# A change to a kernel

A Trainium2 kernel in raw Bass. Each change is traced through the code before it is run; then its result is given, and at the end why.

## The inputs

From the reference program:

~~~python
D_MODEL = 1024
BATCH = 1
SEQ = 512
DEPTH = 2
HEAD_DIM = 64
N_HEADS_A = 8
N_HEADS_B = 8
N_KV_HEADS_B = 2
DILATED_BRANCHES = ((128, 1), (512, 4), (2048, 16))
WINDOW_B = 128
REL_BUCKETS = 32
REL_MAX_DIST = 1024
N_REL_HEADS = N_HEADS_A + N_HEADS_B
D_ATTN_IN = (3 * N_HEADS_A + N_HEADS_B + 2 * N_KV_HEADS_B) * HEAD_DIM
D_ATTN_OUT = (N_HEADS_A + N_HEADS_B) * HEAD_DIM
RWKV_HEAD = 64
RWKV_HEADS = D_MODEL // RWKV_HEAD
DECAY_LORA = 64
AAA_LORA = 64
GATE_LORA = 128
D_FF = 4 * D_MODEL
N_ATTN_LAYERS = (DEPTH + 1) // 2
N_RWKV_LAYERS = DEPTH // 2
NORM_EPS = 1e-6
GN_EPS = 64e-5
NEG_INF = -1e30
F32 = jnp.float32
DEPTH_2 = 1
PLE_DIM = 256
S5_WIDTH = 512
S5_GROUP = 16
S5_GROUPS = S5_WIDTH // S5_GROUP
S5_STATE = 64
S5_DT_MIN = 1e-3
S5_DT_MAX = 1e-1
LRU_WIDTH = 1280
LRU_HEADS = 10
LRU_HEAD_DIM = LRU_WIDTH // LRU_HEADS
LRU_C = 8.0
CONV_WIDTH = 4
IN_COLS = 2 * S5_WIDTH + 2 * LRU_WIDTH + 2 * D_MODEL
_drawn_inputs = setup_inputs
def setup_inputs(seed=0):
    out = dict(first_inputs(seed))
    for name, value in second_inputs(seed + 1).items():
        if name != "x":
            out[name + "_2"] = value
    return out
def setup_inputs(seed=0):
    import zlib
    import numpy as np
    out = dict(_drawn_inputs(seed))
    spreads = {}
    factors = {'attn_sink': 8.0,
     'rk_gn_b': 4.613,
     'rk_w1': 5.709,
     'rk_w2': 6.013,
     's5_a_re_2': 64.0,
     's5_a_im_2': 37.576,
     's5_log_dt_2': 45.056,
     's5_b_re_2': 52.864,
     's5_b_im_2': 54.632,
     's5_c_re_2': 52.768,
     's5_c_im_2': 51.952,
     'conv_b_2': 5.697,
     'lru_b_a_2': 44.761,
     'lru_b_x_2': 8.0,
     'g_post_2': 2.849}
    for name, (base, spread) in spreads.items():
        noise = np.random.default_rng([zlib.crc32(name.encode()), seed]).standard_normal(out[name].shape)
        drawn = base * np.exp(spread * noise) if base else spread * noise
        out[name] = __import__('jax').numpy.asarray(drawn.astype(out[name].dtype))
    for name, factor in factors.items():
        out[name] = (out[name] * factor).astype(out[name].dtype)
    return out
~~~

## The kernel

This version passes the check below. Parts that the changes do not touch are left out, as marked.

~~~python
from contextlib import ExitStack
import numpy as np
import concourse.bass as bass
from concourse import mybir
P = 128
SEQ = 512
D = 1024
DT = D // P
FF = 4 * D
FT = FF // P
HEAD = 64
NORM_EPS = 1e-6
# ... lines 13 to 15 left out
UPB = 8
RING = 4
AHEAD = 2
# ... lines 19 to 21 left out
LEVELS = 6
S5W, S5G, S5N = 512, 32, 64
ST = S5G * S5N // P
XT = S5W // P
LRUW = 1280
LT = LRUW // P
CONV = 4
PLE = 256
TWO_PI = 6.283185
PI_BELOW = 3.1415925
ROUND = 1.5 * 2.0 ** 23
ROUND12 = 1.5 * 2.0 ** 11
TURN_PARTS = [6.28125, 0.0019350051879882812, 3.01991598196e-07]
DECAY = float(np.exp(-0.5))
SINK_W = 3 * P + SEQ
SINK_AT = 4
PAD = SEQ + 2
LPAD = SEQ + CONV - 1
F32 = mybir.dt.float32
F32R = mybir.dt.float32r
ALU = mybir.AluOpType
ACT = mybir.ActivationFunctionType
AX = mybir.AxisListType
DENSE = [
    ("qk", 13, DT), ("v", 5, DT), ("attn_out", DT, DT),
    ("up0a", FT // 2, DT), ("down0a", DT, FT // 2), ("up0b", FT // 2, DT), ("down0b", DT, FT // 2),
    ("r", DT, DT), ("lora_w", 1, DT), ("k", DT, DT), ("lora_a", 1, DT), ("lora_g", 2, DT), ("rv", DT, DT), ("o", DT, DT),
    ("up1a", FT // 2, DT), ("down1a", DT, FT // 2), ("up1b", FT // 2, DT), ("down1b", DT, FT // 2),
    ("w_in", 2 * XT + 2 * LT + 2 * DT, DT), ("lru", 2 * LT, 1), ("glu", 2 * XT, XT), ("w_bs", DT, XT), ("w_bl", DT, LT), ("w_out", DT, DT), ("ple", DT, PLE // P), ("gate", DT, DT),
# ... lines 51 to 57 stand in the diff
    for name, n, k in DENSE:
        first_block[name], first_tile[name] = len(last_tile), tile
        units = n * k
        for b in range(-(-units // UPB)):
            last = min(units, (b + 1) * UPB) - 1
            if b < LED.get(name, 0) - 1:
                lead_count[len(last_tile)] = len(lead_count) + 1
            last_tile.append(tile + last // k + 1)
            split += name in SPLIT
            split_count.append(split)
        tile += n
    return first_block, first_tile, last_tile, split_count, lead_count
FIRST_BLOCK, FIRST_TILE, LAST_TILE, SPLIT_COUNT, LEAD_COUNT = plan()
SHAPE = {name: (n, k) for name, n, k in DENSE}
NBLOCKS = len(LAST_TILE)
IN_TILES = ([("s5x", x) for x in range(XT)] + [("lrux", x) for x in range(LT)] + [("gs", x) for x in range(DT)]
            + [("gl", x) for x in range(DT)] + [("s5g", x) for x in range(XT)] + [("lrug", x) for x in range(LT)])
IN_COLUMN = {"s5x": 0, "s5g": XT, "lrux": 2 * XT, "lrug": 2 * XT + LT, "gs": 2 * XT + 2 * LT, "gl": 2 * XT + 2 * LT + DT}
FOLDED = (2, 6)
JOINED = (3, 7)
# ... lines 78 to 83 stand in the diff
LOW_BY_VECTOR += [FIRST_BLOCK["gate"] + b for b in range(2)]
LOW_BY_VECTOR += [FIRST_BLOCK["r"] + b for b in range(2, DT)] + [FIRST_BLOCK["k"] + b for b in range(4)]
LOW_BY_VECTOR += [FIRST_BLOCK["w_in"] + b for b in range(2, 4)]
def normed_before(n):
    return DT * (n - sum(f < n for f in FOLDED))
def means_before(n):
    return sum(1 if f in FOLDED else 6 if f in JOINED else 0 if f - 1 in JOINED else 2 if f % 2 else DT for f in range(n))
def crossed_sum(x):
    return 4 * x - 2 if x else 1
def added_sums(x):
    return 4 * x + 1
def summed(n):
    return DT - 1 if n in FOLDED else crossed_sum(DT - 1) + 1 if n in JOINED else DT - 2 if n % 2 else 0
def sums_before(n):
    return sum(summed(f) for f in range(n))
BLOCKS = SEQ // P
GATED = 2 * DT + XT + LT
S5_PAIRS = ST // 2
def s5_in_after(p):
    return XT + 3 * p
def s5_out_after(p):
    return XT + 4 + 3 * p
COLS = {}
_at = 0
for _name, _n in [("norm_g", 8 * DT), ("mu_prev", 6 * DT), ("mu_next", 6 * DT), ("k_k", DT), ("k_a", DT),
                  ("r_k", DT), ("gn_w", DT), ("gn_b", DT), ("w0", 2 * DT), ("a0", 2 * DT), ("g_pre", DT),
                  ("g_post", DT), ("a_re", ST), ("a_im", ST), ("log_dt", ST), ("s5_d", XT),
                  ("conv_w", CONV * LT), ("conv_b", LT), ("b_a", LT), ("b_x", LT), ("lam", LT),
# ... lines 112 to 162 left out
def program(nc, t, out):
    ctx = ExitStack()
    with ctx:
# ... lines 166 to 174 left out
        ring = sb("ring", RING * BLOCK)
        ring_lo = rounded("ring_lo", ring, RING * BLOCK)
        ring_hi = ctx.enter_context(nc.sbuf_tensor("ring_hi", [P, RING * BLOCK], F32R))
        h = sb("h", DT * SEQ)
        u = sb("u", DT * PAD)
        u_lo = rounded("u_lo", u, DT * PAD)
        cols = sb("cols", NCOLS)
        consts = sb("consts", NCONST)
        sq = sb("sq", 2 * SEQ)
        spare = sb("spare", SEQ)
        small = sb("small", 64)
        der = sb("der", 6 * DT + DT + 8 * ST + 2 * LT)
        s5c = sb("s5c", ST * 2 * 32)
        arena = sb("arena", ARENA)
        ps = ctx.enter_context(nc.psum_tensor("ps", [P, 8 * SEQ], F32))
        lines_dram = nc.dram_tensor("bias_lines", [16, 2 * SEQ], F32)
        tables_dram = nc.dram_tensor("s5_tables", [ST, P, 2 * SEQ], F32)
        top = [0]
        def take(width):
            a = arena[:, top[0]:top[0] + width]
            top[0] += width
            assert top[0] <= ARENA, top[0]
            return a
        def take_rounded(name, width):
            take(width)
            return rounded(name, arena, width, top[0] - width)
        def take_parts(name, width):
            value, low = take(width), rounded(name + "_lo", arena, width, top[0] - width)
            return value, low, take_rounded(name + "_hi", width)
# ... lines 204 to 210 stand in the diff
            return u[:, bass.ds(i * PAD + 1 + shift, SEQ)]
        def u_lo_tile(i):
            return u_lo[:, bass.ds(i * PAD + 1, SEQ)]
        def col(name, i=0):
            return cols[:, bass.ds(COLS[name] + i, 1)]
        def const(name, i=0, width=P):
            return consts[:, CONSTS[name] + i * width:CONSTS[name] + (i + 1) * width]
        def square_tile(n, x):
            if n in FOLDED:
                return tile(wbuf, x)
            return u_tile(x) if n % 2 else sq[:, x % 2 * SEQ:(x % 2 + 1) * SEQ]
        def root(n):
            at = 32 if n in JOINED else 57 if n - 1 in JOINED else 48
            return small[:, at:at + BLOCKS]
        def root_inverse(n):
            at = 44 if n - 1 in JOINED else 52
            return small[:, at:at + BLOCKS]
        joined_square = small[:, 12:12 + BLOCKS]
        def spread_bank(n):
            return bank(7 if n - 1 in JOINED else 6)
        def joined_tile(c, x):
            return (u_tile(x), sq[:, min(x, 1) * SEQ:(min(x, 1) + 1) * SEQ], tile(by_gain, x))[c]
        def joined_mean(c):
            return bank(5)[:, (c - 1) * BLOCKS:c * BLOCKS] if c else bank(7)[:, 0:BLOCKS]
        def of_head(a, e):
            return a[e * HEAD:(e + 1) * HEAD, :]
        def chunks(a):
            return a.rearrange("p (c s) -> p c s", c=NCH)
# ... lines 239 to 251 left out
        wbuf = take(DT * SEQ)
# ... lines 253 to 260 left out
        pt_sb = [wbuf[:, n * SEQ:(n + 1) * SEQ] for n in range(4)]
# ... lines 262 to 269 left out
        tmp0 = bias0 + ST * 128
        top[0] = stage0
        mid, mid_lo, mid_hi = take_parts("mid", FT // 2 * SEQ)
        by_gain = take(DT * SEQ)
        mlp_u_hi = rounded("mlp_u_hi", arena, DT * SEQ, top[0] - DT * SEQ)
        relu = [take(SEQ) for _ in range(2)]
        turn_a, turn_b = [take(SEQ) for _ in range(2)], [take(SEQ) for _ in range(2)]
        turn_cs = [take(2 * SEQ) for _ in range(2)]
        top[0] = stage0
        rT = wbuf
        y_lo = rounded("y_lo", arena, DT * SEQ)
        k_mix_hi = rounded("k_mix_hi", arena, DT * SEQ, top[0])
        y_hi = rounded("y_hi", arena, DT * SEQ, top[0])
        kk = take(DT * SEQ)
        kTr = take(DT * SEQ)
        r_mix_hi = rounded("r_mix_hi", arena, DT * SEQ, top[0])
        vTr = take(DT * SEQ)
        lo_w, lo_a = take(SEQ), take(SEQ)
        lo_g = [take(SEQ) for _ in range(2)]
        lora2 = take(6 * P)
        pair0 = top[0]
        r_mix_lo = rounded("r_mix_lo", arena, DT * SEQ, top[0])
        k_mix_lo = rounded("k_mix_lo", arena, DT * SEQ, top[0] + DT * SEQ)
        mix_r, mix_k = [take(DT * SEQ) for _ in range(2)]
        mixes = [mix_r, kTr, mix_k, mix_r, vTr, mix_k]
        mix_parts = {0: (r_mix_hi, r_mix_lo), 2: (k_mix_hi, k_mix_lo)}
        top[0] = pair0
        ring_hi_values = rounded("ring_hi_values", ring_hi, RING * BLOCK, dtype=F32)
        of_u, of_ring, of_ring_hi = [[b[:, n * SEQ:(n + 1) * SEQ] for n in range(RING * BLOCK // SEQ)]
                                     for b in (u, ring, ring_hi_values)]
        over_mixes = [take(SEQ) for _ in range(2 * DT)]
        beside = [take(SEQ) for _ in range((ARENA - top[0]) // SEQ - 1)] + [spare[:, :]]
        FEATURES = ["al", "ro", "ka", "be", "kd", "g"]
        homes = [of_u + of_ring_hi[4:], of_ring_hi[0:4] + over_mixes[0:8]]
        feats = [[{name: home[6 * d + n] for n, name in enumerate(FEATURES)} for d in range(2)] for home in homes]
        R = [{"T": over_mixes[12 + d], "L": of_ring[4 + d], "X": of_ring[6 + d], "TT": of_ring[d]} for d in range(2)]
        o_sb, dev = beside[2:4], beside[4:6]
        joined = [arena[:, pair0 + (8 + 2 * d) * SEQ:pair0 + (10 + 2 * d) * SEQ].rearrange("p (n s) -> p n s", n=2)
                  for d in range(2)]
        for d in range(2):
            R[d]["Ma"], R[d]["alT"] = over_mixes[8 + 2 * d], over_mixes[9 + 2 * d]
            R[d]["M0"], R[d]["M1"] = [over_mixes[14:16], beside[0:2]][d]
            R[d]["Q"], R[d]["step"], R[d]["S"] = R[d]["Ma"], R[d]["alT"], R[d]["T"]
        v_u = [[sq[:, e * SEQ:(e + 1) * SEQ] for e in range(2)], of_ring[2:4]]
        p_end = [[take(NCH) for _ in range(2)] for _ in range(2)]
        def over_pairs(body):
            def of_pair(i):
                return (lambda per, c=0: i * per + c) if 0 <= i < DT else None
            for i in range(DT):
                body(i % 2, of_pair(i), of_pair(i - 1), of_pair(i + 1))
        def pair_tile(buf, n):
            return buf[:, bass.ds(n(SEQ), SEQ)]
        def pair_col(name, n, d=0):
            return cols[:, bass.ds(n(1, COLS[name] + d * DT), 1)]
        top[0] = stage0
        in_u_hi = rounded("in_u_hi", arena, DT * SEQ)
        s5x = take(XT * SEQ)
        gs_lo = rounded("gs_lo", arena, DT * SEQ, top[0])
        gs = take(DT * SEQ)
        gl = take(DT * SEQ)
        late = arena[:, top[0]:top[0] + DT * SEQ]
        lrux = take(LT * LPAD)
        take(-LT * LPAD % 8)
        s5_at = top[0]
# ... lines 334 to 347 left out
        rate = [tile(wbuf, n) for n in range(DT)] + [sq[:, n * SEQ:(n + 1) * SEQ] for n in range(2)]
# ... lines 349 to 373 left out
        y_ready, y_taken = sem("y_ready"), sem("y_taken")
# ... lines 375 to 377 left out
        def _(sp):
# ... lines 379 to 447 left out
            b0, t0 = FIRST_BLOCK["w_in"], FIRST_TILE["w_in"]
# ... lines 449 to 475 left out
        def _(pe):
            def dense(name, rhs, steps=1, rhs_ready=None, after=None, lead=None, midway=None):
# ... lines 478 to 480 left out
                wide = LED.get(name, 0)
                def product(i, j, x):
# ... lines 483 to 493 left out
                    y = out_bank(name, j)
# ... lines 495 to 507 left out
                def step(i):
                    first = 0
                    if lead is not None:
                        first = wide or LEAD
                        for x in range(k):
                            lead(x)
                            for j in range(first):
                                if x == 0 and j < LEAD:
# ... lines 516 to 544 left out
            def mean_columns(squares, first, last, out=bank(7)):
                for b in range(BLOCKS):
                    mm = nc.tensor.matmul(out[:, b:b + 1], squares[:, b * P:(b + 1) * P], const("mean", 0, 1),
                                          start=first and b == 0, stop=last and b == BLOCKS - 1)
# ... lines 549 to 710 left out
            first, last = (lambda per, c=0: c), (lambda per, c=0: (DT - 1) * per + c)
# ... lines 712 to 750 left out
            def each_scored(d, F):
                for c in range(NCH):
                    for e in range(2):
                        rows, crossed, at = slice(e * HEAD, (e + 1) * HEAD), slice((1 - e) * HEAD, (2 - e) * HEAD), slice(c * CH, (c + 1) * CH)
                        chain = nc.tensor.matmul(B[d][crossed, at], F["al"][rows, at], F["be"][rows, at], start=True, stop=True)
                        if c == NCH - 1 and e == 1:
                            chain.then_inc(sem("scores_ready"), 1)
                        direct = nc.tensor.matmul(C[d][rows, at], F["ka"][rows, at], F["al"][rows, at], start=True, stop=True)
                direct.then_inc(sem("scores_ready"), 1)
            def each_turned_al(d, F, v=None):
                for c in range(NCH):
                    for e in range(2):
# ... lines 763 to 767 left out
                        mm = nc.tensor.matmul(A[d][crossed, at], F["al"][rows, at], const("eye", 0, CH)[rows, :], start=True, stop=True)
# ... lines 769 to 779 left out
            def each_stacked(outs, F, b, whole=True):
                for c in range(NCH):
                    at = slice(c * CH, (c + 1) * CH)
                    for name, crossed in (("ka", False), ("be", True)):
# ... lines 784 to 796 left out
            def out_variances(n):
                for d in range(2):
                    pe.wait_ge(sem("o_squared"), n(2, d + 1))
                    nc.tensor.matmul(O[d], const("head_sum"), dev[d], start=True, stop=True
                                     ).then_inc(sem("var_ready"), 1)
            def pair(parity, n, prev, nxt):
                F = feats[parity]
                def bonus_quarter(x, q):
# ... lines 805 to 808 left out
                    for e in range(2):
                        rows = slice(e * HEAD, (e + 1) * HEAD)
                        mm = nc.tensor.matmul(C[x][rows, at], const("head_sum")[rows, rows], F[x]["kd"][rows, at], start=True, stop=True)
                    if q == 3:
                        mm.then_inc(sem("bonus_ready"), 1)
                if prev:
                    pe.wait_ge(sem("bonus_done"), prev(2, 2))
# ... lines 816 to 825 left out
                for l in range(1, LEVELS):
# ... lines 827 to 839 left out
                    for d in range(2):
# ... lines 841 to 854 left out
                        if prev and l == 1 and d == 1:
                            pe.wait_ge(sem("v_turned"), n(1, 1))
                            out_variances(prev)
                        if l == 3:
# ... lines 859 to 866 left out
                            each_stacked([C[d], O[d]], F[d], F[d]["ro"]).then_inc(sem("scores_ready"), 1)
# ... lines 868 to 878 left out
                def states_added(d):
                    for j in range(NCH - 1):
                        _, at = of_step(j, d)
                        for e in range(2):
                            mm = nc.tensor.matmul(B[d][e * HEAD:(e + 1) * HEAD, at], F[d][("ka", "be")[e]][:, at], v_u[d][e][:, at],
# ... lines 884 to 891 left out
                def state_outputs(j, d):
                    _, at = of_step(j, d)
                    for e in range(2):
                        rows = slice(e * HEAD, (e + 1) * HEAD)
                        mm = nc.tensor.matmul(O[d][rows, at], R[d]["S"][rows, at], F[d]["ro"][rows, at],
# ... lines 897 to 906 left out
                def step_matrices(d):
                    for j in range(1, NCH - 1):
                        _, at = of_step(j, d)
                        for e in range(2):
                            rows, crossed = slice(e * HEAD, (e + 1) * HEAD), slice((1 - e) * HEAD, (2 - e) * HEAD)
                            mm = nc.tensor.matmul(C[d][rows, at], R[d]["Q"][crossed, at], F[d][("ka", "be")[e]][crossed, at],
# ... lines 913 to 932 left out
                pe.wait_ge(sem("v_copied"), n(2, 2))
                states_added(1)
                if nxt:
                    pe.wait_ge(sem("z_taken"), nxt(6, 6))
                for d in range(2):
                    own_outputs(d)
                for j in range(1, NCH):
                    for d in range(2):
                        _, at = of_step(j, d)
                        pe.wait_ge(sem("state_ready"), n(14, 2 * (j - 1) + d + 1))
                        if j == NCH - 1:
                            continue
                        if j == 1:
                            pe.wait_ge(sem("inner_added"), n(6, 3 + d))
                        for e in range(2):
                            rows = slice(e * HEAD, (e + 1) * HEAD)
                            mm = nc.tensor.matmul(B[d][rows, at], R[d]["step"][rows, at], R[d]["S"][rows, at],
                                                  start=False, stop=True, skip_group_check=True)
                        mm.then_inc(sem("s_ready_rw"), 1)
                    if j == 1:
                        read_by_outputs(1)
                    for d in range(2):
                        if j == 2:
                            pe.wait_ge(sem("inner_added"), n(6, 5 + d))
                        if j > 1:
                            state_outputs(j - 1, d)
                    if j < 5:
                        bonus_quarter((j - 1) // 2, 2 * ((j - 1) % 2))
                        bonus_quarter((j - 1) // 2, 2 * ((j - 1) % 2) + 1)
# ... lines 962 to 969 stand in the diff
            mean_square(5, DT - 1)
            unit_products(2)
            spread_root(5)
            unit_products(16)
            mlp(1, 6)
            def s5_in(p):
                if p == 0:
                    pe.wait_ge(sem("s5b_landed"), 16)
                else:
                    pe.wait_ge(sem("s5_in_taken"), 4 * p)
                pe.wait_ge(y_taken, FIRST_TILE["w_in"] + max(p // 2 + 1, LED["w_in"]))
                for x in range(2):
                    for j in (2 * p, 2 * p + 1):
                        m, rows = j // 4, slice(j % 4 * 32, j % 4 * 32 + 32)
                        mm = nc.tensor.matmul(bank(2 + 2 * (j % 2) + x), s5b[rows, (2 * m + x) * P:(2 * m + x + 1) * P],
                                              tile(s5x, m)[rows, :], start=True, stop=True)
                mm.then_inc(sem("s5_in"), 1)
            def s5_out(p):
                m = p // 2
                if p % 2 == 0 and m >= 2:
                    pe.wait_ge(sem("s5_skipped"), m - 1)
                pe.wait_ge(sem("s5_part"), 3 * (2 * p + 2))
                for n in range(4):
                    for j in (2 * p, 2 * p + 1):
                        rows = slice(j % 4 * 32, j % 4 * 32 + 32)
                        w = s5c[:, j * 64 + n // 2 * 32:j * 64 + (n // 2 + 1) * 32]
                        v = s5_pair(j, n in (1, 3))
                        v = v[:, 0:SEQ] if n in (0, 3) else v[:, SEQ:2 * SEQ]
                        mm = nc.tensor.matmul(bank(6 + m % 2)[rows, :], w, v, start=n == 0, stop=n == 3)
# ... lines 999 to 1006 left out
            dense("w_in", lambda x: (tile(in_u_hi, x), u_lo_tile(x)), lead=split_tile(3), after=s5_slot)
# ... lines 1008 to 1032 left out
        def _(act):
            def squares(n, x, src):
                if n % 2 == 0 and n not in FOLDED and x >= 2:
                    act.wait_ge(sem("sq_used"), means_before(n) + x - 1)
                nc.scalar.activation(square_tile(n, x), src, ACT.Square).then_inc(sem("sq_ready"), 1)
            def split_high(b, i=0, step=0):
                slot = slice(b % RING * BLOCK, (b % RING + 1) * BLOCK)
                act.wait_ge(landed[b % RING], i * (16 * step // RING) + 16 * (b // RING + 1))
                nc.scalar.activation(ring_hi[:, slot], ring[:, slot], ACT.Copy).then_inc(sem("weights_high"), 1)
            def split_u_high(n, u_hi):
                for x in range(DT):
                    if n - 1 in JOINED:
                        act.wait_ge(sem("normed"), normed_before(n - 1) + min(2 * x + 3, 2 * DT))
                    else:
                        act.wait_ge(sem("normed"), normed_before(n) + x + 1)
                    nc.scalar.activation(tile(u_hi, x), u_tile(x), ACT.Copy).then_inc(sem("u_high"), 1)
            def load_root():
                nc.scalar.activation(small[:, 56:57], const("eps", 3, 1), ACT.Sqrt)
            def root_mean(n):
                act.wait_ge(sem("sq_used"), means_before(n) + 4 if n in JOINED else means_before(n + 1))
                if n:
                    act.wait_ge(sem("root_inverted"), n)
                nc.scalar.activation(root(n), bank(7)[:, 0:BLOCKS], ACT.Sqrt, bias=const("eps", 0, 1)).then_inc(sem("rms_ready"), 1)
            def joined_root(n):
                act.wait_ge(sem("sq_summed"), sums_before(n))
                nc.scalar.activation(root(n), joined_square, ACT.Sqrt).then_inc(sem("rms_ready"), 1)
            def pre_norm(n):
                for x in range(DT):
                    if n == 0:
                        act.wait_ge(sem("x_loaded"), 16)
                    else:
                        act.wait_ge(sem("h_ready"), (n // 2 - 1) * DT + x + 1)
                    if n in FOLDED:
                        g = col("norm_g", n * DT + x)
                        nc.scalar.activation(tile(mlp_u_hi, x), tile(h, x), ACT.Copy, scale=g).then_inc(sem("u_high"), 1)
# ... lines 1068 to 1082 stand in the diff
            def take_tile(name, x, dst, func=ACT.Copy, **kw):
                act.wait_ge(y_ready, FIRST_TILE[name] + x + 1)
                nc.scalar.activation(dst, out_bank(name, x), func, **kw).then_inc(y_taken, 1)
            act.wait_ge(sem("x_loaded"), 16)
            for x in range(3):
                squares(0, x, tile(h, x))
            act.wait_ge(sem("cols_loaded"), 16)
            nc.scalar.activation(derived(DT_, ST), cols[:, COLS["log_dt"]:COLS["log_dt"] + ST], ACT.Exp
                                 ).then_inc(sem("dt_exp"), 1)
            for x in range(3, DT):
                squares(0, x, tile(h, x))
                if x < 3 + AHEAD + 1:
                    split_high(x - 3)
            act.wait_ge(sem("consts_loaded"), 16)
            root_mean(0)
            split_u_high(0, attn_u_hi)
            act.wait_ge(sem("s5_angles"), 1)
            nc.scalar.activation(derived(MAG, ST), derived(X_, ST), ACT.Exp).then_inc(sem("s5_exp"), 1)
            nc.scalar.activation(tmp(0), derived(X_, ST), ACT.Tanh, scale=0.5).then_inc(sem("s5_exp"), 1)
            act.wait_ge(sem("lam_abs"), 1)
            nc.scalar.activation(tmp(10)[:, 0:LT], tmp(9)[:, 0:LT], ACT.Exp, scale=-1.0).then_inc(sem("s5_exp"), 1)
            nc.scalar.activation(tmp(1), derived(TH_, ST), ACT.Sin).then_inc(sem("s5_exp"), 1)
            nc.scalar.activation(tmp(2), derived(TH_, ST), ACT.Sin, scale=0.5).then_inc(sem("s5_exp"), 1)
            for x in range(DT):
                if x:
                    split_high(x + AHEAD)
                if x == 2:
                    act.wait_ge(sem("lines_summed"), 2)
                    act.dma_start(lines_dram[:, :], line_sb).then_inc(sem("lines_stored"), 16)
                act.wait_ge(y_ready, FIRST_TILE["qk"] + x + 1)
                nc.scalar.activation(by_block(tile(qT, x))[:, :, ::-1], by_block(bank((FIRST_TILE["qk"] + x) % 2)), ACT.Copy,
                                     scale=float(HEAD) ** -0.5).then_inc(y_taken, 1)
            for x in range(5):
                split_high(DT + x + AHEAD)
                take_tile("qk", DT + x, tile(kT, x))
            for x in range(5):
                split_high(DT + 5 + x + AHEAD)
# ... lines 1120 to 1134 left out
            def turned(n):
# ... lines 1136 to 1138 left out
                nc.scalar.activation(pt_sb[n % 4][:, 0:key_width(n)], bank(4 + n % 2, key_width(n)), ACT.Copy
                                     ).then_inc(sem("pt_taken"), 1)
            def output_high(idx):
                act.wait_ge(sem("o_ready"), 4 * (idx + 1))
                nc.scalar.activation(by_block(tile(attnT_hi, idx // 2 + idx % 2 * 4)), head_output(idx), ACT.Copy
# ... lines 1144 to 1153 left out
            take_out("attn_out", 1, splits=AHEAD)
            def turn_table(j):
# ... lines 1156 to 1165 left out
                nc.scalar.activation(c, c, ACT.Copy, scale=-2.0, bias=1.0).then_inc(sem("table_step"), 1)
                act.wait_ge(sem("table_step"), 4 * j + 4)
                act.dma_start(tables_dram[j], cs).then_inc(sem(f"table_stored_{j % 2}"), 16)
            def mlp(n, first_norm):
                split_high(FIRST_BLOCK[f"up{n}a"] + AHEAD)
                pre_norm(first_norm)
                split_high(FIRST_BLOCK[f"up{n}a"] + AHEAD + 1)
                def positive(j, i=0):
# ... lines 1174 to 1177 left out
                    nc.scalar.activation(relu[j % 2], out_bank(name, j % (FT // 2)), ACT.Relu).then_inc(sem("relu_ready"), 1)
                def mid_high(j, i=0):
                    act.wait_ge(sem("mid_ready"), i * 8 + (n * FT + j + 1))
                    at = bass.ds(i * (8 * SEQ) + j % (FT // 2) * SEQ, SEQ)
                    nc.scalar.activation(mid_hi[:, at], mid[:, at], ACT.Copy).then_inc(sem("mid_high"), 1)
                for half, part in enumerate("ab"):
                    b0 = FIRST_BLOCK[f"up{n}{part}"]
                    if half == 0:
                        split_high(b0 + RING)
                        for j in range(WIDE):
                            positive(j)
                        for j in range(WIDE, FT // 2):
                            split_high(b0 + j + AHEAD)
# ... lines 1191 to 1193 left out
                    else:
                        with act.Fori(0, 2) as i:
                            for j in range(8):
                                split_high(b0 + j + AHEAD, i, 8)
# ... lines 1198 to 1200 left out
                    for x in range(DT):
                        for b in range(b0 + 2 * x + AHEAD, b0 + 2 * x + 2 + AHEAD):
                            split_high(b)
                        if half == 0:
# ... lines 1205 to 1207 left out
                            nc.scalar.activation(tile(wbuf, x), bank((t0 + x) % 2), ACT.Copy).then_inc(y_taken, 1)
                            if n == 1 and x < DT - 2:
                                turn_table(2 * x)
                        else:
                            act.wait_ge(y_taken, t0 + x + 1)
                            squares(first_norm + 1, x, tile(wbuf, x))
                            g = col("norm_g", (first_norm + 1) * DT + x)
                            nc.scalar.activation(joined_tile(2, x), tile(wbuf, x), ACT.Square, scale=g).then_inc(sem("sq_ready"), 1)
# ... lines 1216 to 1222 left out
            split_high(FIRST_BLOCK["r"] + AHEAD)
            split_high(FIRST_BLOCK["r"] + AHEAD + 1)
            act.wait_ge(sem("mu_ready"), 1)
            def mix_start(m, x):
# ... lines 1227 to 1233 left out
                nc.scalar.activation(tile(mixes[m], x), u_tile(x), ACT.Copy, scale=der[:, at:at + 1]
                                     ).then_inc(sem("mix_started"), 1)
            def mix_high(m, x):
                act.wait_ge(sem("mixed"), m * DT + x + 1)
                nc.scalar.activation(tile(mix_parts[m][0], x), tile(mixes[m], x), ACT.Copy).then_inc(sem("mix_high"), 1)
            def mix_starts(m):
                for x in range(DT):
                    mix_start(m, x)
                    if m == 0:
                        mix_high(m, x)
                        if x >= 4:
                            split_high(FIRST_BLOCK["r"] + x)
            def take_split(name, dst, after, beside=None, early=0):
                b0 = FIRST_BLOCK[name]
                wide = LED[name]
                for b in range(b0 + RING + early, b0 + wide + AHEAD):
                    split_high(b)
                for x in range(DT):
                    if wide <= x < DT - AHEAD:
                        split_high(b0 + x + AHEAD)
                    if after is not None and x >= DT - AHEAD:
                        split_high(FIRST_BLOCK[after] + x + AHEAD - DT)
                    take_tile(name, x, tile(dst, x))
# ... lines 1257 to 1268 left out
            def kk_square(x):
                if x >= 2:
                    act.wait_ge(sem("kk_summed"), x - 1)
                nc.scalar.activation(sq[:, x % 2 * SEQ:(x % 2 + 1) * SEQ], tile(kTr, x), ACT.Square,
# ... lines 1273 to 1276 left out
            def feature(n, F, step, d, b=3):
                act.wait_ge(sem("z_ready"), n(6, 2 * step + d + 1))
                z = bank(4 * d + b)
                if step == 0:
                    nc.scalar.activation(F[d]["ka"], z, ACT.Sigmoid, bias=pair_col("w0", n, d)
                                         ).then_inc(sem("z_taken"), 1)
                elif step == 1:
                    nc.scalar.activation(F[d]["be"], z, ACT.Sigmoid, bias=pair_col("a0", n, d)
                                         ).then_inc(sem("z_taken"), 1)
                else:
                    nc.scalar.activation(F[d]["g"], z, ACT.Copy).then_inc(sem("z_taken"), 1)
# ... lines 1288 to 1290 left out
            def decays(n, F, d):
                act.wait_ge(sem("decay_scanned"), n(2, d + 1))
                nc.scalar.activation(F[d]["ka"], F[d]["ro"], ACT.Exp, scale=DECAY).then_inc(sem("decays_ready"), 1)
                act.wait_ge(sem("decays_ready"), n(4, 2 * d + 1))
                nc.scalar.activation(F[d]["ro"], F[d]["ro"], ACT.Exp, scale=-DECAY).then_inc(sem("decays_ready"), 1)
            def take_value(x):
                take_tile("rv", x, tile(vTr, x))
            first, last = (lambda per, c=0: c), (lambda per, c=0: (DT - 1) * per + c)
            mix_starts(0)
            mix_starts(1)
            take_split("r", rT, "k", k_mix_beside, LED["r"] + AHEAD - RING)
            split_high(FIRST_BLOCK["k"] + AHEAD)
# ... lines 1303 to 1305 left out
            split_high(FIRST_BLOCK["k"] + AHEAD + 1)
            for x in range(5, DT):
                mix_high(2, x)
            take_split("k", kTr, None, lora_mixes_beside)
# ... lines 1310 to 1343 left out
            def taken(dst, src, name):
                nc.scalar.activation(dst, src, ACT.Copy).then_inc(sem(name), 1)
# ... lines 1346 to 1354 left out
            def y_high(n):
                act.wait_ge(sem("pair_done"), n(1, 1))
                nc.scalar.activation(pair_tile(y_hi, n), pair_tile(rT, n), ACT.Copy).then_inc(sem("y_high"), 1)
# ... lines 1358 to 1361 left out
            def pair(parity, n, prev, nxt):
                F, G = feats[parity], feats[1 - parity]
# ... lines 1364 to 1371 left out
                for l in range(1, LEVELS):
# ... lines 1373 to 1385 left out
                    if l == 4:
                        for d in range(2):
                            act.wait_ge(sem("scores_ready"), n(11, 10 + d))
                            taken(F[d]["ka"], bank(4 * d + 2), "turned")
                            taken(F[d]["be"], bank(4 * d + 3), "turned")
# ... lines 1391 to 1398 left out
                act.wait_ge(sem("inner_ready"), n(8, 3))
                taken(chunks(R[0]["Q"]), parts(0)[:, :, 1, :], "inner_taken")
                for e in range(2):
                    ins = nc.scalar.activation(of_head(chunks(v_u[0][e]), 1 - e), of_head(parts(0), 1 - e)[:, :, 0, :], ACT.Copy)
                ins.then_inc(sem("inner_taken"), 1)
                for j in range(NCH - 1):
                    for d in range(2):
                        c = j if d == 0 else NCH - 1 - j
                        to = c + 1 if d == 0 else c - 1
                        act.wait_ge(sem("s_ready_rw"), n(14, 2 * j + d + 1))
                        if j == 0:
                            act.wait_ge(sem("p_end_ready"), n(2, d + 1))
                        nc.scalar.activation(R[d]["S"][:, to * CH:(to + 1) * CH], bank(4 * d + 1)[:, c * CH:(c + 1) * CH], ACT.Identity,
                                             scale=p_end[parity][d][:, c:c + 1]).then_inc(sem("state_ready"), 1)
                    if nxt and j == 0:
                        decays(nxt, G, 1)
                    if prev and j == 3:
                        y_high(prev)
                    if nxt and nxt(1) < DT - 1 and j == NCH - 2:
                        nc.scalar.preload_act_table_set("sigmoid_and_others")
                    if not nxt and j in (4, 5):
                        split_high(FIRST_BLOCK["o"] + j - 4)
                if prev:
                    act.wait_ge(sem("pair_done"), n(1))
                for d in range(2):
                    act.wait_ge(sem("o_ready_rw"), n(2, d + 1))
                    taken(o_sb[d], bank(4 * d + 3), "o_copied")
            over_pairs(pair)
            nc.scalar.preload_act_table_set("natural_log_exp_and_others")
# ... lines 1428 to 1435 stand in the diff
            split_u_high(8, in_u_hi)
            t0 = FIRST_TILE["w_in"]
            for n, (name, x) in enumerate(IN_TILES):
                if n == 0:
                    for b in range(RING, LED["w_in"] + AHEAD):
                        split_high(FIRST_BLOCK["w_in"] + b)
                if LED["w_in"] <= n < len(IN_TILES) - AHEAD:
                    split_high(FIRST_BLOCK["w_in"] + n + AHEAD)
                act.wait_ge(y_ready, t0 + n + 1)
                src = out_bank("w_in", n)
                if name == "s5x":
                    nc.scalar.activation(tile(s5x, x), src, ACT.Copy).then_inc(y_taken, 1)
                elif name == "lrux":
                    nc.scalar.activation(lrux[:, x * LPAD + CONV - 1:(x + 1) * LPAD], src, ACT.Copy).then_inc(y_taken, 1)
                elif name in ("gs", "gl"):
                    nc.scalar.activation(tile(gs if name == "gs" else gl, x), src, ACT.Sigmoid).then_inc(y_taken, 1)
                else:
                    k = n - XT - LT - 2 * DT
                    if k == 0:
                        act.wait_ge(sem("s5_out"), S5_PAIRS)
                    if k >= 2:
                        act.wait_ge(y_taken, t0 + n - 1)
                    nc.scalar.activation(sgt[k % 2], src, ACT.Sigmoid).then_inc(sem("silu_sigmoid"), 1)
                    if k == 5:
                        for m in range(XT):
                            act.wait_ge(sem("s5_skipped"), m + 1)
                            nc.scalar.activation(tile(s5x, m), tile(s5x, m), ACT.Gelu_apprx_tanh).then_inc(sem("gelu_ready"), 1)
            t0 = FIRST_TILE["lru"]
            act.wait_ge(y_taken, t0)
# ... lines 1465 to 1497 left out
            for x in range(DT):
                if x == 4:
                    act.wait_ge(sem("p_loaded"), 16)
                    nc.scalar.activation(pT_hi[:, :], pT, ACT.Copy).then_inc(sem("p_high"), 1)
                if x in (6, 7):
                    split_high(b0 + x - 6)
                act.wait_ge(sem("merged"), x + 1)
                nc.scalar.activation(tile(in_u_hi, x), tile(gs, x), ACT.Copy).then_inc(sem("merged_high"), 1)
            take_out("w_out", 9, late, splits=2)
            b0 = FIRST_BLOCK["gate"]
            def high_of_h(x):
                act.wait_ge(sem("h_ready"), 4 * DT + x + 1)
                nc.scalar.activation(tile(in_u_hi, x), tile(h, x), ACT.Copy).then_inc(sem("h_high"), 1)
            for x in range(DT):
                take_tile("ple", x, tile(gl, x))
                if x in (0, 1):
                    split_high(b0 + x)
                if x >= 3:
                    high_of_h(x - 3)
            split_high(b0 + 2)
            for x in range(DT - 3, DT):
                high_of_h(x)
            split_high(b0 + 3)
            for x in range(DT):
# ... lines 1522 to 1525 left out
                if x == 1:
                    split_high(b0 + 4)
                if 2 <= x < DT - 4:
                    split_high(b0 + x + 4)
                if x == 1:
                    split_high(b0 + 5)
        @block.vector
        def _(dve):
# ... lines 1534 to 1546 left out
            def scaled(g, x, src, dst, by=bank(6)):
                V_.scalar_tensor_tensor(out=dst, in0=src, scalar=col(g[0], g[1] + x), in1=by,
# ... lines 1549 to 1568 left out
            def crossed(n, x):
# ... lines 1570 to 1572 left out
                V_.scalar_tensor_tensor(out=joined_tile(1, x), in0=tile(wbuf, x), scalar=col("norm_g", n * DT + x), in1=tile(h, x),
# ... lines 1574 to 1592 left out
            def branch_scaled(n, x):
                scaled(("norm_g", n * DT), x, tile(wbuf, x), tile(wbuf, x))
            def branch_added(n, x, normed):
                dve.wait_ge(sem("normed"), normed_before(n) + normed)
                V_.tensor_tensor(tile(h, x), tile(h, x), tile(wbuf, x), ALU.add).then_inc(sem("h_ready"), 1)
# ... lines 1598 to 1605 left out
                dve.wait_ge(sem("weights_high"), SPLIT_COUNT[b])
# ... lines 1607 to 1609 left out
            def post_norm(n, g, buf=wbuf, split=None):
# ... lines 1611 to 1755 left out
            def mlp(n, first_norm):
                def evacuate(part, j, i=0):
# ... lines 1758 to 1760 left out
                    TT(mid[:, at], out_bank(f"up{n}{part}", j), relu[j % 2], ALU.mult).then_inc(y_taken, 1)
# ... lines 1762 to 1793 left out
                for x in range(DT):
# ... lines 1795 to 1797 left out
                    TT(tile(wbuf, x), tile(wbuf, x), bank((t0 + x) % 2), ALU.add).then_inc(y_taken, 1)
# ... lines 1799 to 1848 left out
            for n in range(DT + 2):
# ... lines 1850 to 1855 left out
                if n >= 2:
                    x = n - 2
                    dve.wait_ge(sem("kk_inverse"), x + 1)
                    STT(out=tile(kk, x), in0=tile(kTr, x), scalar=col("k_k", x), in1=tile(kk, x),
# ... lines 1860 to 1863 left out
            def decay_sums(n, F, d):
                r = F[d]
                dve.wait_ge(sem("z_taken"), n(6, 1 + d))
                src, dst = (r["ka"], r["ro"]) if d == 0 else (r["ka"][:, ::-1], r["ro"][:, ::-1])
                V_.tensor_tensor_scan(dst, const("carry", 0, SEQ), src, 0.0, ALU.mult, ALU.add
                                      ).then_inc(sem("decay_scanned"), 1)
            def kd_factor(n, F, d):
                dve.wait_ge(sem("z_taken"), n(6, 3 + d))
                TS(F[d]["kd"], F[d]["be"], pair_col("k_a", n), der[:, bass.ds(n(1, OMKA), 1)], ALU.mult, ALU.add
                   ).then_inc(sem("kd_factor"), 1)
            def decayed_kk(n, F, ends_at, d):
                r = F[d]
                to, at, first = [(slice(1, CH), slice(0, CH - 1), 0), (slice(0, CH - 1), slice(1, CH), CH - 1)][d]
                al, by = chunks(r["al"]), chunks(pair_tile(kk, n))
                dve.wait_ge(sem("decays_ready"), n(4, 2 * (d + 1)))
                V_.tensor_copy(ends_at[d], ends(r["ro"], d)).then_inc(sem("p_end_ready"), 1)
                STT(out=al[:, :, to], in0=chunks(r["ro"])[:, :, at], scalar=-1.0, in1=by[:, :, to],
                    op0=ALU.mult, op1=ALU.mult)
                TS(al[:, :, first], by[:, :, first], -1.0, None, ALU.mult).then_inc(sem("al_ready"), 1)
            def decayed_r(n, F, d):
                dve.wait_ge(sem("p_end_ready"), n(2, d + 1))
                dve.wait_ge(sem("al_ready"), n(2, d + 1))
                TT(F[d]["ro"], F[d]["ro"], pair_tile(rT, n), ALU.mult).then_inc(sem("features_v"), 1)
            def bonus_terms(n, F, d):
                r = F[d]
                dve.wait_ge(sem("features_p"), n(2, d + 1))
                STT(out=r["kd"], in0=r["kd"], scalar=pair_col("r_k", n), in1=pair_tile(rT, n), op0=ALU.mult,
# ... lines 1891 to 1895 left out
            def out_bonus(n, F, d):
                dve.wait_ge(sem("bonus_ready"), n(2, d + 1))
                TT(F[d]["al"], pair_tile(vTr, n), bank(4 * d + 2), ALU.mult).then_inc(sem("bonus_done"), 1)
# ... lines 1899 to 1901 left out
            def out_with_bonus(n, F, d):
                dve.wait_ge(sem("o_scaled"), n(2, d + 1))
                dve.wait_ge(sem("bonus_done"), n(2, d + 1))
                STT(out=o_sb[d], in0=o_sb[d], scalar=pair_col("gn_w", n), in1=F[d]["al"], op0=ALU.mult, op1=ALU.add
# ... lines 1906 to 1917 left out
            def pair(parity, n, prev, nxt):
                F, G = feats[parity], feats[1 - parity]
# ... lines 1920 to 1975 left out
                for d in range(2):
                    dve.wait_ge(sem("inner_ready"), n(8, 7 + d))
                    used = slice(1, NCH) if d == 0 else slice(0, NCH - 1)
                    ro = chunks(F[d]["ro"])[:, used]
                    TT(ro, ro, chunks(bank(4 * d))[:, used], ALU.add).then_inc(sem("inner_added"), 1)
# ... lines 1981 to 1992 left out
            first, last = (lambda per, c=0: c), (lambda per, c=0: (DT - 1) * per + c)
# ... lines 1994 to 2003 left out
            for d in range(2):
                out_scaled(last, d)
            for d in range(2):
                out_with_bonus(last, final, d)
            for d in range(2):
                out_gated(last, final, d)
            out_summed(last)
            y_low(last)
            sum_squares(5)
            post_norm(5, ("norm_g", 5 * DT), kTr, split=2)
            mlp(1, 6)
            branch_scaled(7, 0)
            for y in range(DT + 1):
# ... lines 2017 to 2026 left out
                if y in (3, 5):
                    split_low("w_in", 2 + (y == 5))
            t0 = FIRST_TILE["w_in"]
# ... lines 2030 to 2079 left out
            for k in range(XT + LT):
                dst = tile(s5g, k) if k < XT else tile(lrug, k - XT)
# ... lines 2082 to 2084 left out
                TT(dst, bank((t0 + first + k) % 2), sgt[k % 2], ALU.mult).then_inc(y_taken, 1)
# ... lines 2086 to 2149 left out
        def _(pool):
# ... lines 2151 to 2159 left out
                pool.wait_ge(sem("weights_high"), i * step + SPLIT_COUNT[b])
# ... lines 2161 to 2167 left out
            for b in range(FIRST_BLOCK["attn_out"] + AHEAD):
# ... lines 2169 to 2176 left out
            for b in range(FIRST_BLOCK["attn_out"] + AHEAD, FIRST_BLOCK["up0a"]):
                split_low(b)
            split_stream(FIRST_BLOCK["up0a"], FIRST_BLOCK["r"])
# ... lines 2180 to 2183 left out
            def features(n, F, d):
                r = F[d]
                pool.wait_ge(sem("kd_factor"), n(2, d + 1))
                G.tensor_tensor(r["kd"], r["kd"], pair_tile(kTr, n), ALU.mult).then_inc(sem("kd_ready"), 1)
                G.tensor_tensor(r["be"], r["be"], pair_tile(kk, n), ALU.mult).then_inc(sem("rate_kk"), 1)
                pool.wait_ge(sem("decays_ready"), n(4, 2 * (d + 1)))
                pool.wait_ge(sem("rate_kk"), n(2, d + 1))
                G.tensor_tensor(r["be"], r["be"], r["ka"], ALU.mult).then_inc(sem("be_ready"), 1)
                pool.wait_ge(sem("be_ready"), n(2, d + 1))
                pool.wait_ge(sem("kd_ready"), n(2, d + 1))
                G.tensor_tensor(r["ka"], r["ka"], r["kd"], ALU.mult).then_inc(sem("features_p"), 1)
# ... lines 2195 to 2215 left out
            split_stream(FIRST_BLOCK["o"], FIRST_BLOCK["w_in"])
            b0 = FIRST_BLOCK["w_in"]
            split_low(b0)
            split_low(b0 + 1)
            pool.wait_ge(y_ready, FIRST_TILE["w_in"])
# ... lines 2221 to 2250 left out
def lay_out(**inputs):
# ... lines 2252 to 2263 left out
    w_in = units(a["w_in_2"][0])
    parts = {"qk": units(qk), "v": units(v), "attn_out": units(wo),
             "lora_w": units(both(a["rk_w1"])), "lora_a": units(both(a["rk_a1"])), "lora_g": units(both(a["rk_g1"])),
             "r": units(a["rk_w_r"][0]), "k": units(a["rk_w_k"][0]), "rv": units(a["rk_w_v"][0]), "o": units(a["rk_w_o"][0]),
             "w_in": np.stack([w_in[IN_COLUMN[name] + x] for name, x in IN_TILES]), "glu": units(glu), "w_bs": units(a["w_bs_2"][0]), "lru": lru,
# ... lines 2269 to 2275 left out
    for name, n, k in DENSE:
        wide = LED.get(name, 0)
# ... lines 2278 to 2322 left out
~~~

## The check

Each version is built for the chip and then run in the instruction-level simulator with its race detector on. The run must end, and the outputs must be finite and agree with the reference within bounds. A version can fail by a data race, a semaphore race, a deadlock, NaN or inf, wrong values, a read of memory that it has not written, or a refusal by the build. The simulator fills memory that was never written with NaN and refuses most reads of bytes that still belong to an earlier tile.

## Change 1, to the kernel above

~~~diff
--- before.py
+++ after.py
@@ -51,7 +51,7 @@
 ]
 SPLIT = {"qk", "v", "attn_out", "r", "k", "o", "w_in", "up0a", "down0a", "up0b", "down0b", "up1a", "down1a", "up1b", "down1b",
          "w_out", "ple", "gate"}
-LED = {"up0a": 3, "r": 6, "k": 3, "up1a": 3, "w_in": 4}
+LED = {"up0a": 3, "r": 6, "k": 3, "o": 3, "up1a": 3, "w_in": 4}
 def plan():
     first_block, first_tile, last_tile, split_count, lead_count = {}, {}, [], [], {}
     tile = split = 0
@@ -78,6 +78,7 @@
 MIXES = [("r", 0), ("lora_w", 1), ("k", 2), ("lora_a", 4), ("lora_g", 5), ("rv", 3)]
 NORM_STEPS = 6
 LATE_TABLES = 3
+OUT_SUMS_AT = 2
 LEAD = 2
 WIDE = 3
 LOW_BY_VECTOR = []
@@ -204,7 +205,9 @@
         def bank(b, width=SEQ):
             return ps[:, b * SEQ:b * SEQ + width]
         def out_bank(name, j):
-            return bank(j if LEAD <= j < LED.get(name, 0) else (FIRST_TILE[name] + j) % 2)
+            if LEAD <= j < LED.get(name, 0):
+                return bank(j + 2 if name == "o" else j)
+            return bank((FIRST_TILE[name] + j) % 2)
         def tile(buf, i):
             return buf[:, bass.ts(i, SEQ)]
         def u_tile(i, shift=0):
@@ -962,8 +965,9 @@
                 for d in range(2):
                     state_outputs(NCH - 1, d).then_inc(sem("o_ready_rw"), 1)
             over_pairs(pair)
-            out_variances(last)
             def last_outputs(x):
+                if x == OUT_SUMS_AT:
+                    out_variances(last)
                 pe.wait_ge(sem("y_split"), x + 1)
             dense("o", lambda x: (tile(y_hi, x), tile(y_lo, x)), lead=last_outputs, midway=summed_squares(5))
             unit_products(5)
@@ -1068,15 +1072,13 @@
                     squares(n, x, tile(h, x))
                 if n not in FOLDED:
                     root_mean(n)
-            def take_out(name, n, dst=wbuf, splits=0, splits_next=False):
+            def take_out(name, n, dst=wbuf, splits=0, ahead=AHEAD):
                 for x in range(DT):
-                    if splits_next and x >= DT - AHEAD:
-                        split_high(FIRST_BLOCK[name] + x + AHEAD)
-                    if splits and x + AHEAD < DT + splits:
-                        split_high(FIRST_BLOCK[name] + x + AHEAD)
+                    if splits and x + ahead < DT + splits:
+                        split_high(FIRST_BLOCK[name] + x + ahead)
                     act.wait_ge(y_ready, FIRST_TILE[name] + x + 1)
-                    squares(n, x, bank((FIRST_TILE[name] + x) % 2))
-                    nc.scalar.activation(tile(dst, x), bank((FIRST_TILE[name] + x) % 2), ACT.Copy).then_inc(y_taken, 1)
+                    squares(n, x, out_bank(name, x))
+                    nc.scalar.activation(tile(dst, x), out_bank(name, x), ACT.Copy).then_inc(y_taken, 1)
                     if x == DT - 2:
                         load_root()
                 root_mean(n)
@@ -1428,8 +1430,9 @@
             out_squares(last)
             out_logs(last)
             out_inverses(last)
+            split_high(FIRST_BLOCK["o"] + AHEAD)
             y_high(last)
-            take_out("o", 5, kTr, splits=AHEAD)
+            take_out("o", 5, kTr, splits=AHEAD, ahead=AHEAD + 1)
             mlp(1, 6)
             split_high(FIRST_BLOCK["w_in"] + AHEAD)
             split_high(FIRST_BLOCK["w_in"] + AHEAD + 1)
~~~

### Trace

1. The diff, hunk by hunk.
- `LED` gains `"o": 3`. This alters `lead_count`, `first` in `dense`, the layout's `wide`, and `out_bank("o", 2)`.
- `OUT_SUMS_AT = 2` is a new constant.
- `out_bank` sends tile j=2 of "o" to `bank(4)`. Other led products keep `bank(j)`.
- PE: `out_variances(last)` moves from before `dense("o", ...)` into `last_outputs` at x == 2. It touches O[d], dev[d], `o_squared` and `var_ready`.
- `take_out` loses `splits_next`, gains `ahead`, and reads `out_bank(name, x)`.
- ACT: one `split_high(FIRST_BLOCK["o"] + AHEAD)` now stands before `y_high(last)`, and `take_out("o", ...)` starts with `ahead=AHEAD + 1`. This touches ring, ring_hi and `weights_high`.

2. Numbers. Tiles before "o": 13+5+8+16+8+16+8 = 74, then r 8, lora_w 1, k 8, lora_a 1, lora_g 2, rv 8, so `FIRST_TILE["o"]` is 102. Blocks before it: 13+5+8+16+16+16+16 = 90, then 8+1+8+1+2+8 = 28, so `FIRST_BLOCK["o"]` is 118. With RING 4, blocks 118, 119, 120 and 121 use slots 2, 3, 0 and 1.

3. Banks. Tiles 0 and 1 of "o" go to banks 0 and 1, tile 2 to bank 4, and tiles 3 to 7 alternate 1, 0, 1, 0, 1. `o_copied` reads `bank(4 * d + 3)`, so O is banks 3 and 7. The bonus is in banks 2 and 6 (`bank(4 * d + 2)`). Does the early start of "o" overwrite something still read? Bank 1 is read by the state activations, and at j == NCH - 1 PE waits for `state_ready` at `n(14, 2 * (j - 1) + d + 1)`, the pair's last state increments. Banks 0 and 4 are read by the `inner_added` additions, and PE waits for `n(6, 5 + d)` at j == 2. The variances in banks 3 and 7 meet none of banks 0, 1 and 4. Using bank 2 for tile 2 would have met C[0], which `out_bonus` reads; the `j + 2` avoids it.

4. Could the moved `out_variances` deadlock with block 120? ACT splits block 120 only after `out_inverses(last)`. By name that depends on the variances, which PE now issues at x = 2. If the led weights lay tile by tile, tile j=2 at x=0 would need block 120 and PE would stop. For "r", though, LED is 6 while the ring holds 4 blocks, and the lead runs x outside and j inside. Six whole-tile blocks cannot be resident together, so the layout of a led product has to be x-major. For "o", unit 3x + j then gives block 118 units 0 to 7 (through x=2, j=1), block 119 units 8 to 15 (through x=5, j=0), and block 120 from x=5, j=1. The layout lines that use `wide` are left out, but that count fits `b < LED - 1` in `lead_count`. PE reaches x == 2 with only block 118 needed, and it issues the variances before it wants block 120. No cycle is seen there.

5. The early y tiles. `pe.wait_ge(sem("y_split"), x + 1)` for x = 0, 1, 2 concerns pairs 0 to 2. ACT runs `y_high(prev)` inside each pair at j == 3, so those do not depend on the last pair's variances. Tile 7 does, and it comes after x = 2.

6. Split sequence. Blocks 118 and 119 are split at j 4 and 5 of the last pair, and block 120 by the new line. `take_out` with ahead 3 and splits 2 runs while x + 3 < 10, so x = 0 to 6 give blocks 121 to 127. Before, x + 2 < 10 gave 120 to 127. Each block is split once and in order. The other `take_out` calls shown pass `splits` with the default ahead of 2, and none shown passes `splits_next`.

7. What bytes does the advanced split write? `split_high(120)` writes `ring_hi[:, slot]` for slot 0. `homes[0]` is `of_u + of_ring_hi[4:]`, and feature index 6d + n needs 12 tiles. u gives 8, so ring_hi gives 8 in all and one block is two SEQ tiles. Slot 0 is therefore `of_ring_hi[0]` and `of_ring_hi[1]`.

8. Who else owns them? `homes[1]` is `of_ring_hi[0:4] + over_mixes[0:8]`. With `FEATURES = ["al", "ro", ...]`, home 1, d = 0 has al in `of_ring_hi[0]` and ro in `of_ring_hi[1]`. The last pair is i = 7, so parity is `i % 2` = 1, which is home 1. The write lands on the last pair's al and ro for d = 0. Blocks 118 and 119 fall on `of_ring_hi[4:8]`, home 0, which belongs to the previous pair; that is why they may be split inside the last pair.

9. Are al and ro dead by then? ro is last read by `state_outputs(NCH - 1, d)` on PE, and ACT waits for `o_ready_rw` before `o_copied`, so ro is closed. al is different: `out_bonus` writes the bonus into it (`TT(F[d]["al"], ... bank(4 * d + 2), ALU.mult)`), and `out_with_bonus` reads it (`in1=F[d]["al"]`). Vector's tail runs `out_scaled(last, d)` for both d, then `out_with_bonus(last, final, d)`, after waiting for `o_scaled`.

10. What orders the ACT write after that read? Before the change the first split of block 120 followed `y_high(last)`, whose `act.wait_ge(sem("pair_done"), n(1, 1))` stands behind the last pair's finished output, and hence behind `out_with_bonus`. Now the split stands ahead of that wait. Its only visible wait is `landed[b % RING]`, on the DMA into ring slot 0. That slot is `of_ring[0:2]`, R's TT, a different buffer whose use ends earlier in the pair. By name, `out_inverses` on ACT precedes `out_scaled` on Vector, so finishing it cannot imply the later `out_with_bonus` read. The Trainium skill's overview says engines run in parallel and are ordered only by semaphores. ACT can write `of_ring_hi[0]` while Vector is still in `out_scaled`, and Vector then reads weight highs as the bonus.

11. Could `landed` carry the order? The sync lines that load the "o" blocks are left out. They would have to wait for the last pair's output before loading slot 0, and the ring's tenants (TT, L, X, v_u) show no need for that. Nothing printed closes the gap.

12. Remaining place: `squares(n, x, out_bank(name, x))` for x = 2 reads bank 4 after `y_ready` 105, and the copy reads the same bank before `y_taken`. That agrees with the product's bank.

13. Weighing. Banks, split counts and the moved variances hold. The advanced `split_high` overwrites the d = 0 al of the last pair, with no printed order against `out_with_bonus`. Wrong values would follow from the same overlap, but the detector meets the unordered write and read first. The forecast is a data race on ring_hi slot 0; the hidden loader wait is the only doubt.

Verdict before the run: it fails with a data race (chance of passing: 13 in 100).

### Result

The version failed with a data race.

~~~text
RaceCondition: Single-core race (core 0)
WRITE(ring_hi) without proper synchronization with prior op WRITE(ring_hi_values_63) which is DVE instruction #1209, but this WRITE is only synchronized with DVE instructions through #1208.
Prior Instruction I-21396 : DVE TensorTensor wait:S[bonus_ready]>=15 out=[dt.float32@ring_hi_values_63_set:[[4096, 128], [1, 512]]] in=[dt.float32@arena_set+15872:[[30800, 128], [1, 512]], dt.float32@ps_set+1024:[[4096, 128], [1, 512]]] op=AluOpType.mult  update:S[bonus_done]++1
Current Instruction I-17821 : ACT Activation wait:S[weights_landed_0]>=496 out=[dt.float32r@ring_hi_set:[[4096, 128], [1, 1024]]] in=[dt.float32@ring_set:[[4096, 128], [1, 1024]], 0, 1, 0] func=ActivationFunctionType.Copy  update:S[weights_high]++1
Prior Instruction Traceback:
  File 
~~~

## Trying a fix

Steps 7 to 10 found this fault. The ACT write is block 120 into `ring_hi` slot 0 (496 = 16 * 31); DVE #1209 is `out_bonus` for d = 0 (15 = 14 + 1), so even al's bonus write, before the read in step 10, is unordered.

~~~diff
--- before.py
+++ after.py
@@ -1431,4 +1431,5 @@
             out_logs(last)
             out_inverses(last)
+            act.wait_ge(sem("pair_done"), last(1, 1))
             split_high(FIRST_BLOCK["o"] + AHEAD)
             y_high(last)
~~~

`last(1, 1)` is 8, the count `y_high(last)` waited for before the old first split, so both al accesses precede the write. The likely x-major layout needs only block 118 before PE issues the variances, so the wait closes no cycle; ACT passing `out_inverses` supports that. Blocks 121 to 127 each need only a tile already taken. Hidden loader and split counts for the newly led product, or a race in bank 4, remain the risk. Chance of passing: 80 in 100.

The patched version passed the check.

The pass confirms that `pair_done` at 8 orders the split, and that the new wait closes no cycle in the simulator; no chip ran it. It cures the fault but adds more order than needed: only the d = 0 al matters, yet the wait covers the last pair's whole output. The split's overlap with that tail is given up. Moving the split below `y_high(last)` would also serve. The forecast's x-major layout and block 121 to 127 claims rest on left-out lines. The lines that raise `pair_done` are left out too, so how much of the last pair's output it covers is read from the names and the code order.

## Why change 1 failed

The rule, from the message and the Trainium skill's overview page, is that accesses by two engines to the same bytes, at least one of them a write, need an order made by semaphores, directly or through a chain. Before the change, `y_high(last)` and its `pair_done` wait stood ahead of this split. A chip is exposed too: weights could replace the bonus before `out_with_bonus` reads it, or a late bonus could replace weights.

The trace in hindsight. The forecast of a data race was right, and steps 7 to 10 decided it. Step 13 is false in "the detector meets the unordered write and read first": the message names two writes, the split and `out_bonus`. Step 10 had followed the later read in `out_with_bonus`; step 9 had quoted the reported write without testing its order.

The doubt of step 11 is settled: the split's own wait on the landed weights did not order it after that write. Step 4 inferred an x-major layout with its lines left out, and step 5 took the meaning of `y_split` from its name. The patched version keeps the moved `out_variances` and the led "o", and its pass shows no deadlock there.

To carry over. When a write, such as a weight split, is moved ahead of a wait, compute the bytes it covers, here its ring slot, list every buffer aliased onto them, and find what orders the last write as well as the last read of each before it. An alias reused late, as `"al"` is for the bonus, is the one to follow to its end.
